# A change to a kernel

A Trainium2 kernel in raw Bass. Each change is traced through the code before it is run; then its result is given, and at the end why.

## The inputs

From the reference program:

~~~python
D_MODEL = 1024
BATCH = 1
SEQ = 256
DEPTH = 1
DEC_BATCH = 8
DEC_SEQ = 8
PAST_LEN = 1024
PAGE_SIZE = 128
HEAD_DIM = 64
N_HEADS = D_MODEL // HEAD_DIM
A_HEADS = N_HEADS // 2
B_HEADS = N_HEADS - A_HEADS
B_KV_HEADS = 2
B_GROUP = B_HEADS // B_KV_HEADS
A_PATTERNS = ((128, 1), (512, 4), (2048, 16))
A_BUF_MAX = 2048
CMP_LEN = 32
CMP_STRIDE = 16
CMP_HID = 256
SEL_BLOCK = 64
SEL_TOPN = 16
WIN = 512
BAND_BLOCK = 128
SEL_QBLOCK = 16
ROPE_THETA = 500000.0
ROT_DIM = HEAD_DIM // 4
ATTN_SCALE = HEAD_DIM ** -0.5
PEER_HEADS = 8
PEER_KEYS = 128
PEER_EXPERTS = PEER_KEYS * PEER_KEYS
PEER_DK = 256
PEER_TOPK = 16
PEER_CHUNK = 256
LN_EPS = 1e-5
DN_ALPHA = (2 * DEPTH) ** 0.25
DN_BETA = (8 * DEPTH) ** -0.25
PROJ_SIZES = (A_HEADS * HEAD_DIM,) * 3 + (B_HEADS * HEAD_DIM,) + (B_KV_HEADS * HEAD_DIM,) * 6 + (3 * B_HEADS,)
PROJ_DIM = sum(PROJ_SIZES)
kernel_name = 'hymba_longnet_nsa_peer'
~~~

The reference program's inputs, by name, type and shape:

~~~text
x_prompt: float32 [1, 256, 1024]
x_sample: float32 [8, 8, 1024]
cache_a_k: float32 [1, 8, 1024, 8, 64]
cache_a_v: float32 [1, 8, 1024, 8, 64]
cache_cmp_k: float32 [1, 80, 128, 2, 64]
cache_cmp_v: float32 [1, 80, 128, 2, 64]
cache_sel_k: float32 [1, 80, 128, 2, 64]
cache_sel_v: float32 [1, 80, 128, 2, 64]
cache_win_k: float32 [1, 8, 512, 2, 64]
cache_win_v: float32 [1, 8, 512, 2, 64]
page_table: int32 [8, 8]
w_in: float32 [1, 1024, 2840]
w_o: float32 [1, 1024, 1024]
cmp_pe_k: float32 [1, 32, 64]
cmp_w1_k: float32 [1, 2048, 256]
cmp_w2_k: float32 [1, 256, 64]
cmp_pe_v: float32 [1, 32, 64]
cmp_w1_v: float32 [1, 2048, 256]
cmp_w2_v: float32 [1, 256, 64]
ln1_g: float32 [1, 1024]
ln1_b: float32 [1, 1024]
ln2_g: float32 [1, 1024]
ln2_b: float32 [1, 1024]
peer_wq: float32 [1, 1024, 2048]
peer_k1: float32 [1, 8, 128, 128]
peer_k2: float32 [1, 8, 128, 128]
peer_u: float32 [1, 16384, 1024]
peer_v: float32 [1, 16384, 1024]
~~~

## The kernel

This version passes the check below. Parts that the changes do not touch are left out, as marked.

~~~python
from contextlib import ExitStack
import numpy as np
import concourse.bass as bass
from concourse import mybir
F32 = mybir.dt.float32
F32R = mybir.dt.float32r
BF16 = mybir.dt.bfloat16
I32 = mybir.dt.int32
U32 = mybir.dt.uint32
ALU = mybir.AluOpType
ACT = mybir.ActivationFunctionType
AX = mybir.AxisListType
class Names:
    pass
P = 128
D = 1024
KD = D // P
SEQ = 256
NB = 8
NT = 8
ROWS = SEQ + NB * NT
TILES = 3
RT = [P, P, NB * NT]
PAST = 1024
HD = 64
HEADS = 8
KVH = 2
G = HEADS // KVH
# ... lines 29 to 41 left out
PAGES = PAST // P
CMP_W1 = 16
NC_S = 63
NC_P = 15
# ... lines 46 to 62 left out
def evac(act, t, s, n):
    if n:
        act.wait_ge(s["evac"], 3 * n)
    for i in range(TILES):
# ... lines 67 to 75 left out
        for dst, a, b in w_places(t, n, i):
            ins = act.activation(dst, src[:, a:b], ACT.Copy)
        ins.then_inc(s["evac"], 1)
def evac_last(ve, t, s, n):
    ve.wait_ge(s["h_low"], n + 1)
    ve.wait_ge(s["evac"], 3 * n + 2)
    for dst, a, b in w_places(t, n, 2):
        ins = ve.scalar_tensor_tensor(dst, t.psum[0:64, 3 * (n % 2) + 2, a:b], 1.0, t.low[:, a:b], ALU.mult, ALU.add)
# ... lines 84 to 90 left out
        mm = pe.transpose(t.psum[:, 6 + g % 2, c * P:c * P + r], t.hr[i][0:r, (4 * y + c) * P:(4 * y + c + 1) * P], t.c0[0:r, 0:r])
# ... lines 92 to 96 left out
def own_lo(ve, t, s, a):
    ve.wait_ge(s["own_hi"], 4)
    for k in range(KVH):
        for x in range(2):
            (dst, src), hi = own_groups(t.xpl, t.rows_turned, a, k, x), own_groups(t.xph, t.rows_turned, a, k, x)[0]
            ins = ve.tensor_tensor(dst, src, hi.bitcast(F32), ALU.subtract)
# ... lines 103 to 129 left out
def project_block(nc, d, t, s):
    with ExitStack() as ctx:
        sb = lambda n, sh, dt=F32: ctx.enter_context(nc.sbuf_tensor(n, sh, dt))
        xT = t.big[:, 0:KD * ROWS].rearrange("p (k n) -> p k n", k=KD)
# ... lines 134 to 203 left out
        def _(act):
# ... lines 205 to 231 left out
            for a in range(2):
                for k in range(KVH):
                    for x in range(2):
                        dst, src = own_groups(t.xph, t.rows_turned, a, k, x)
                        ins = act.activation(dst, src, ACT.Copy)
                ins.then_inc(s["own_hi"], 1)
        @block.vector
        def _(ve):
            cos = lambda i: c0[:, P + HALF * i:P + HALF * (i + 1)]
            sin = lambda i: c0[:, P + HALF * (TILES + i):P + HALF * (TILES + i + 1)]
            def split(u):
                n, x = steps[u]
                c = 2 * WCOLS[n]
                ve.wait_ge(s["w_hi"], u + 1)
                if n == 0:
                    k = slice(2 * x, 2 * x + 2)
                    ve.tensor_tensor(xh[:, k, ROWS:HWC], xT[:, k, SEQ:ROWS], xh[:, k, SEQ:ROWS].bitcast(F32), ALU.subtract)
                    ve.tensor_tensor(xl(2 * x, 2), xT[:, k, 0:SEQ], xh[:, k, 0:SEQ].bitcast(F32), ALU.subtract)
                if u >= 2:
                    ve.wait_ge(s["w_used"], u - 1)
                ve.tensor_tensor(wl[:, u % 2, 0:c], w[u % 3][:, 0:c], wh[:, u % 2, 0:c].bitcast(F32), ALU.subtract).then_inc(s["w_lo"], 1)
            def turn_rope(i):
# ... lines 254 to 263 left out
                for j, (a, b) in enumerate([(x1, cb), (x2, sn), (x2, cb), (x1, sn)]):
                    ins = ve.tensor_tensor(rt[0:r, j], a, b, ALU.mult)
# ... lines 266 to 294 left out
def keep_copy(gp, d, s, c):
    b, x = c // 10, c % 10
    r = slice(32 * (x % 4), 32 * (x % 4 + 1))
    if x < 4:
        dst, src = d.keep_ak[b, r], d.a_k[b, r, :, NT:PAST]
    elif x < 8:
        r = slice(r.start, min(r.stop, P - 1))
        dst, src = d.keep_av[b, r], d.a_v[b, r.start + 1:r.stop + 1]
    elif x == 8:
        dst, src = d.keep_wk[b], d.w_k[b, :, NT:512]
# ... lines 305 to 312 stand in the diff
def load_first_pages(eng, t, d, s, p):
    r = eng.value_load(t.ptab[0:1, p:p + 1], min_val=0, max_val=79)
    eng.dma_start(t.raw[:, :, p], d.cmp_pool[bass.ds(r, 1)].rearrange("o a p n -> p (o a) n")).then_inc(s["cmp_first"], 16)
def load_cmp_pages(eng, t, d, s, u):
    w, a = CMP_U[u]
    for p in range(2 * PAGES):
        r = eng.value_load(t.ptab[0:1, bass.ds(2 * PAGES * w + p, 1)], min_val=0, max_val=79)
        eng.dma_start(t.raw[:, u % 2, p], d.cmp_pool[bass.ds(r, 1), a].rearrange("o p n -> p (o n)")).then_inc(s[f"cmp_pg{u % 2}"], 16)
KINDS = ["A", "cmp", "sel", "win"]
PUNITS = [x for i in range(2) for x in [(i, c, "A") for c in range(4)] + [(i, c, k) for c in range(4) for k in KINDS[1:]]]
NU = len(PUNITS)
# ... lines 324 to 332 left out
NKA, NKW = PAST + NT, 512 + NT
# ... lines 334 to 347 left out
def compress_block(nc, d, t, s):
    with ExitStack() as ctx:
        sb = lambda n, sh, dt=F32: ctx.enter_context(nc.sbuf_tensor(n, sh, dt))
        hid = sb("cmp_hidden", [P, 2, 2, SEG + OWN])
        bias = sb("cmp_bias", [P, 2, 2])
# ... lines 353 to 360 left out
        top = sb("smp_top", [64, NB, 8])
# ... lines 362 to 364 left out
        bank = lambda i: t.psum[:, i]
# ... lines 366 to 370 left out
        hk, TT, OT, ident, ca = t.hk, t.TT, t.OT, t.c0[:, 0:P], t.ca
        units = CMP_U
        NUC = len(units)
        run = [(CMP_SEG, SEG + OWN), (0, OWN + SEG)] + [(CMP_SEG, SEG)] * (NUC - 2)
        first = lambda u: CMP_SEG - run[u][0]
# ... lines 376 to 382 stand in the diff
                return range(max(t - 1, 0), t)
            if t < CHOICE:
                a, n = 8, CHOICE - 9
                return range(a + (STEPS - a) * (t - 9) // n, a + (STEPS - a) * (t - 8) // n)
            return range(0)
        def rows_used(eng, u, j):
            if j < 3:
                eng.wait_ge(s["rows_used"], 3 * u + j + 1)
            else:
                eng.wait_ge(s["cmp_hid"], 2 * u + 2)
        @block.sync
        def _(sp):
# ... lines 395 to 400 left out
            for u in range(2, NUC):
                sp.wait_ge(s["pages_lo"], 4 * (u - 1))
                if u == CMP_KEYS + 2:
                    sp.wait_ge(s["cmp_hid"], 2 * CMP_KEYS)
                    sp.dma_start(t.ka[0], d.a_k[0]).then_inc(s["ld_ka0"], 16)
                    sp.dma_start(t.va[:, 0].rearrange("p j n -> p (j n)"), d.a_v[0]).then_inc(s["ld_v0"], 16)
                load_cmp_pages(sp, t, d, s, u)
                if u == 3:
                    sp.wait_ge(s["gate"], 2)
                    sp.dma_start(d.gate_rows, t.gates[0:RT[2], 2, :]).then_inc(s["out0"], 16)
# ... lines 411 to 413 left out
            sp.wait_ge(s["pages_lo"], 4 * (NUC - 1))
            load_sel_pages(sp, t, d, s, 0)
            sp.wait_ge(s["out_kv"], 16 * 6)
            sp.wait_ge(s["p_scores"], NU)
            sp.wait_ge(s["p_pv"], NU)
# ... lines 419 to 432 stand in the diff
            gp.wait_ge(s["diag_zero"], 2)
            gp.wait_ge(s["turned_out"], 1)
            def q_diag(x):
                i, c, k = PUNITS[last_reader(x)]
                q = {"A": QA0, "cmp": QB0, "win": QR0}[k] + c
                if x >= 4:
                    gp.wait_ge(s["p_scores"], last_reader(x - 4) + 1)
                for e in range(2):
# ... lines 441 to 452 stand in the diff
            gp.wait_ge(s["out0"], 16 * 6)
            gp.wait_ge(s["p_q"], 4)
# ... lines 455 to 459 left out
            for u in range(NUC):
                if u:
                    gp.wait_ge(s["cmp_hid"], 2 * u)
                for j in range(4):
                    if 1 <= u < 5:
                        if j:
                            rows_used(gp, u, j - 1)
                        for x in range(2):
                            keep_copy(gp, d, s, 48 + 8 * (u - 1) + 2 * j + x)
                    for v in prompt_steps(u, j):
# ... lines 470 to 477 stand in the diff
                a = units[u][1]
                S, N = run[u]
# ... lines 480 to 483 left out
                for r in range(2 * j, 2 * j + 2):
                    for h in range(2):
# ... lines 486 to 491 left out
                        if r == 7:
                            mm.then_inc(s["cmp_hid"], 1)
                    if r % 2 and j < 3:
                        mm.then_inc(s["rows_used"], 1)
# ... lines 496 to 498 left out
            def second(u):
# ... lines 500 to 505 left out
                for k in range(KVH):
                    o = slice(k * HD, (k + 1) * HD)
                    parts = [(first(u) + P * k, P, 0)] + ([(own(u) + 16 * k, NC_P, P)] if u == 0 else [])
# ... lines 509 to 512 left out
                    else:
                        parts = [(first(u) + P * k + 64 * b, NC_S, P * b) for b in range(2)] + ([(own(u) + 16 * k, NC_P, 2 * P)] if u == 1 else [])
# ... lines 515 to 518 left out
            def p_scores(u):
# ... lines 520 to 524 left out
                keys = {"A": TT[:, KA0 + c, 0:n], "cmp": t.kc[:, NB, 0:min(n, NC_P)], "sel": TT[:, KS0, 0:n], "win": TT[:, KW0, 0:n]}[k]
# ... lines 526 to 570 left out
            def block_scores():
                pe.wait_ge(s["diag"], 12)
                pe.wait_ge(s["cmp_done"], CMP_KEYS)
                pe.wait_ge(s["p_OT"], NU // 2)
# ... lines 575 to 590 left out
            for u in range(NUC):
                for j in range(4):
# ... lines 593 to 599 stand in the diff
                    prompt(u, j)
            second(NUC - 1)
        @block.scalar
        def _(act):
            def p_exp(u):
                n = prompt_shape(u)[0]
                act.wait_ge(s["p_max"], u + 1)
                for e in range(2):
                    v = pp[:, u % 4, e, 0:n]
                    ins = act.activation(v, v, ACT.Exp, bias=nm[:, 2 * u + e:2 * u + e + 1], accum_out=sm[:, 2 * u + e:2 * u + e + 1])
                ins.then_inc(s["p_exp"], 1)
            def p_out(u):
# ... lines 612 to 617 left out
                act.activation(dst, src, ACT.Copy).then_inc(s["p_turned_out"], 1)
# ... lines 619 to 657 left out
            for u in range(NUC):
                for j in range(4):
                    if u == 0:
# ... lines 661 to 665 left out
                        if j == 1:
                            act.wait_ge(s["evac"], 12)
                            act.activation(t.gates[:, 0:2, :], hk[:, 0:2, HK_GL:HK_W], ACT.Exp, scale=-1.0).then_inc(s["gate_e"], 1)
                            act.activation(t.gates[0:RT[2], 2, :], hk[0:RT[2], 2, HK_GL:HK_W], ACT.Exp, scale=-1.0).then_inc(s["gate_e"], 1)
# ... lines 670 to 677 left out
                    if (u, j) == (NUC - 1, 0):
                        act.wait_ge(s["i_mm"], 2)
                        act.wait_ge(s["diag_zero"], 6)
# ... lines 681 to 690 stand in the diff
            def sample_queries():
                ve.wait_ge(s["diag_zero"], 6)
                ve.wait_ge(s["turned_out"], 8)
                ve.wait_ge(s["turned_act"], 7)
                for c in range(4):
                    for e in range(2):
                        h = slice(e * HD, (e + 1) * HD)
# ... lines 698 to 704 left out
            def p_mask(u):
                i, c, k = PUNITS[u]
                n = prompt_shape(u)[0]
                ve.wait_ge(s["p_scores"], u + 1)
# ... lines 709 to 724 left out
            def p_weigh(u):
# ... lines 726 to 733 left out
                if k != "A":
                    br = KINDS.index(k) - 1
# ... lines 736 to 741 left out
                for e in range(2):
                    v = pp[:, u % 4, e, 0:n]
                    ins = ve.tensor_scalar(v, v, rs[:, 2 * u + e:2 * u + e + 1], None, ALU.mult)
# ... lines 745 to 809 left out
            for u in range(NUC):
                for j in range(4):
# ... lines 812 to 831 left out
                    if u < 2 and j == 3:
                        for h in range(2):
                            ve.wait_ge(s["cmp_hid"], 2 * u + h + 1)
                            c = own(u) + 32
                            ve.tensor_copy(bias[:, u, h:h + 1], ph[h][:, c:c + 1]).then_inc(s["cmp_bias"], 1)
                    if (u, j) == (0, 3):
# ... lines 838 to 844 stand in the diff
            choose()
def attention_block(nc, d, t, s, front):
    with ExitStack() as ctx:
        sb = lambda n, sh, dt=F32: ctx.enter_context(nc.sbuf_tensor(n, sh, dt))
        wk = sb("att_work", [P, 2 * (NKA + SB_COLS)])
        ka = t.ka
        va = t.va
# ... lines 852 to 866 left out
        hk, TT, OT, ident = t.hk, t.TT, t.OT, t.c0[:, 0:P]
        ca, gs = t.ca, t.gs
        bank = lambda i: t.psum[:, i]
        chunk = lambda b, n: 6 * b + n
        @block.sync
        def _(sp):
            wo = t.big[:].rearrange("p (k n) -> p k n", k=KD)
            def keys(b):
                if b < NB:
                    sp.wait_ge(s["s_scores"], chunk(b - 2, 3) + 1)
# ... lines 877 to 885 stand in the diff
                    sp.wait_ge(s["s_pv"], b - 1)
                if b >= 2:
                    sp.dma_start(va[:, q].rearrange("p j n -> p (j n)"), d.a_v[b]).then_inc(s[f"ld_v{q}"], 16)
                    sp.dma_start(vw[:, q].rearrange("p j n -> p (j n)"), d.w_v[b]).then_inc(s[f"ld_v{q}"], 16)
                sp.dma_start(vn[0:NT, q, 0:512], d.o_av[o:o + NT, :]).then_inc(s[f"ld_v{q}"], 16)
                sp.dma_start(vn[0:NT, q, 512:768], d.o_kv[o:o + NT, 256:512]).then_inc(s[f"ld_v{q}"], 16)
# ... lines 892 to 894 left out
            keys(2)
            for b in range(2, NB):
                keys(b + 1)
                if b + 1 < NB:
# ... lines 899 to 904 stand in the diff
                gp.memset(vn[:, q], 0.0).then_inc(s["new_zero"], 1)
            gp.memset(t.TT[:, 11:16:4, 0:P], 0.0).then_inc(s["new_zero"], 1)
            gp.memset(zAn[:], 0.0).then_inc(s["new_zero"], 1)
            for done in front.values():
                gp.sem_clear(done)
        @block.tensor
        def _(pe):
# ... lines 912 to 916 left out
            def scores(b):
# ... lines 918 to 923 left out
                pe.matmul(o[0:64, 16:24], qn[:, 1, b, :], TT[:, KW0, r], start=True, stop=True).then_inc(s["s_scores"], 1)
# ... lines 925 to 956 left out
                    mm = pe.transpose(o[0:NT, 384:512], a[:, PAST:NKA], ident)
                mm.then_inc(s["s_turned"], 1)
# ... lines 959 to 965 stand in the diff
                sel, win, cmp = o[0:64, 2 * P:3 * P], o[64:P, 3 * P:4 * P], o[64:P, P:2 * P]
                for j in range(9):
# ... lines 968 to 989 left out
                pe.transpose(bank(7)[:, P:P + 64], oB[:, b % 2, :], ident[0:64, 0:64]).then_inc(s["s_out_turned"], 1)
            def first_outputs(part):
# ... lines 992 to 998 stand in the diff
            for b in range(NB + 2):
                if b < NB:
# ... lines 1001 to 1015 left out
        def _(act):
# ... lines 1017 to 1025 left out
            def s_out(b, n):
# ... lines 1027 to 1031 left out
                if n < 2:
                    ins = act.activation(zA[:, q, 4 * n:4 * n + 4, :].rearrange("p j r -> p (j r)"), o, ACT.Copy)
                elif n == 2:
                    ins = act.activation(TT[:, 8 + 4 * q:10 + 4 * q, 0:256], o.rearrange("p (e n) -> p e n", e=2), ACT.Copy)
                else:
# ... lines 1037 to 1040 left out
                    ins = act.activation(zAn[0:NT, q, :], o[0:NT, 384:512], ACT.Copy)
                ins.then_inc(s["s_turned_out"], 1)
            def s_OT(b):
# ... lines 1044 to 1046 left out
                for e in range(2):
                    h = slice(e * HD, (e + 1) * HD)
                    act.activation(OT[h, 0:4, r], o[h, 0:P].rearrange("p (c q) -> p c q", c=4)[:, :, e * NT:(e + 1) * NT], ACT.Copy)
                    ins = act.activation(OT[h, 4:8, r], o[h, P:P + 64].rearrange("p (k g q) -> p k g q", k=KVH, g=G)[:, e], ACT.Copy)
# ... lines 1051 to 1119 left out
TOPK = 16
# ... lines 1121 to 1126 left out
class Norm:
# ... lines 1128 to 1131 left out
    def moments(self, ve, i, halves=None):
# ... lines 1133 to 1174 left out
    def scale(self, act, i):
        act.wait_ge(self.s["ln_fac"], 2 * (self.turn(i) + 1))
        mv, y = self.mv[0:RT[i], i, :], self.y(i)[:, LEFT[self.first + i]:D]
        act.activation(y, y, ACT.Identity, scale=mv[:, 2:3], bias=mv[:, 3:4]).then_inc(self.s["ln_scaled"], 1)
# ... lines 1179 to 1185 left out
EARLY, EARLY_R, EARLY_X, EARLY_T = 32, 15, 12, 14
# ... lines 1187 to 1190 left out
def early_hidden(pe, t, s, n, u):
    if n >= 2:
        pe.wait_ge(s["hp_out"], n - 1)
    for k in range(KD):
        mm = pe.matmul(t.psum[:, 5 + 2 * (n % 2), 0:SEQ], u[:, k * P:(k + 1) * P], t.xT[:, k, 0:SEQ], start=(k == 0), stop=(k == KD - 1))
    mm.then_inc(s["hp_mm"], 1)
# ... lines 1197 to 1205 left out
def route_block(nc, d, t, s):
    with ExitStack() as ctx:
        sb = lambda n, sh, dt=F32: ctx.enter_context(nc.sbuf_tensor(n, sh, dt))
        wo = t.big[:].rearrange("p (k n) -> p k n", k=KD)
# ... lines 1210 to 1214 left out
        xT = t.xT
# ... lines 1216 to 1219 left out
        ixf = sb("top_idxf", [P, 2, 4, TOPK])
# ... lines 1221 to 1233 left out
        gT = sb("gates_turned", [P, SEQ])
# ... lines 1235 to 1240 left out
        OT, x1, ident = t.OT, t.x1, t.c0[:, 0:P]
        bank = lambda i: t.psum[:, i]
# ... lines 1243 to 1276 left out
        def _(pe):
            def early(n):
                pe.wait_ge(s[f"ld_p{n % 4}"], 16 * (n // 4 + 1))
                early_hidden(pe, t, s, n, t.big[:, n % 4 * D:(n % 4 + 1) * D])
# ... lines 1281 to 1416 left out
                    gp.tensor_tensor(t.x1l[:], xT[:, :, 0:SEQ], t.x1h[:].bitcast(F32), ALU.subtract).then_inc(s["x_lo"], 1)
        @block.vector
        def _(ve):
# ... lines 1420 to 1457 left out
                ve.tensor_copy(ixf[:, q], ix[:, q]).then_inc(s["ixf"], 1)
# ... lines 1459 to 1483 left out
            def after(ins):
                step[0] += 1
                ins.then_inc(s["split"], 1)
                ve.wait_ge(s["split"], step[0])
# ... lines 1488 to 1493 left out
            for i in range(2):
# ... lines 1495 to 1497 left out
                ve.tensor_copy(gT[:, r], bank(i)[:, P:2 * P]).then_inc(s["id_out"], 1)
            ve.wait_ge(s["id_out"], 2)
            after(ve.tensor_copy(ii[:, 0, :], cT[:]))
            after(ve.tensor_scalar(ii[:, 1, :], ii[:, 0, :], 7, None, ALU.logical_shift_right))
            after(ve.tensor_copy(t.i1[:], ii[:, 1, :]))
# ... lines 1503 to 1511 stand in the diff
BIG_IOTA = BIG_HG + 4 * SEQ
UN = 4
UP = 8
NS = NB * NT
def expert_block(nc, d, t, s):
    with ExitStack() as ctx:
        sb = lambda n, sh, dt=F32: ctx.enter_context(nc.sbuf_tensor(n, sh, dt))
# ... lines 1519 to 1522 left out
        ln = t.big[:, 4 * D:6 * D].rearrange("p (s n) -> p s n", s=2)
        uh, ul = sb("u_hi", [P, 2, D], F32R), sb("u_lo", [P, 2, D], F32R)
        with ExitStack() as only:
            A = only.enter_context(nc.sbuf_tensor("gated_i1", [P, 2, GT, P], F32))
            up = only.enter_context(nc.sbuf_tensor("early_u", [P, 2, D], F32))
        vh, vl = sb("v_hi", [P, 2, D], F32R), sb("v_lo", [P, 2, D], F32R)
        hg = t.big[:, BIG_HG:BIG_HG + 2 * SEQ].rearrange("p (s n) -> p s n", s=2)
# ... lines 1530 to 1535 stand in the diff
        none = sb("none", [P, 512], BF16)
        h4 = sb("sample_h4", [P, UN])
        hs = sb("sample_h", [P, 64])
        half_sums = t.OT[:].rearrange("p k n -> p (k n)")
        acc, low = half_sums[:, 0:D], half_sums[0:64, D:2 * D]
# ... lines 1541 to 1543 left out
        bank = lambda i: t.psum[:, i]
# ... lines 1545 to 1549 left out
        x1h, x1l = t.x1h, t.x1l
        GROUPS, STEPS = SEQ // GRP, GRP // GT
# ... lines 1552 to 1557 stand in the diff
        def _(sp):
            def load_u(n, p, m):
                sp.wait_ge(s["u_lo"], n - 1)
# ... lines 1561 to 1567 left out
            def load_h(e, m):
                sp.dma_start(t.hp[:, m], d.early[bass.ds(e, 1)].rearrange("a p r -> p (a r)")).then_inc(s[f"ld_h{m}"], 16)
            sp.wait_ge(s["hp_mm"], EARLY_R)
            load_early(sp, d, t, s, EARLY_R + 3)
            for m in range(2):
                sp.wait_ge(s["hp_mm"], EARLY_R + m + 2)
                sp.dma_start(us[:, m], d.peer_u[m + 1]).then_inc(s[f"ld_u{m}"], 16)
            for m in range(2):
                sp.wait_ge(s["hp_mm"], EARLY_R + m + 4)
# ... lines 1577 to 1612 left out
        def _(pe):
            pe.sem_inc(s["c_mm"], 2)
            pe.sem_inc(s["y_mm"], 1)
            def product1(n, q):
                pe.wait_ge(s["u_lo"], n + 1)
                pe.wait_ge(s["gelu"], n)
                for k in range(KD):
                    kc = slice(k * P, (k + 1) * P)
# ... lines 1621 to 1624 left out
            def product2(p, q):
                pe.wait_ge(s["hw_lo"], p + 3)
                pe.wait_ge(s["v_lo"], p + 1)
                parts = ((hwh, vh), (hwh, vl), (hwl, vh))
                for i in range(2):
                    r = slice(i * P, (i + 1) * P)
                    for x, h in [(x, h) for x in range(3) for h in range(2)]:
                        a, b = parts[x]
                        mm = pe.matmul(bank(2 * i + h), a[:, q, r], b[:, q, 512 * h:512 * (h + 1)], start=False, stop=False, skip_group_check=True)
                mm.then_inc(s["y_mm"], 1)
# ... lines 1635 to 1656 stand in the diff
                    for k in range(KD):
                        kc = slice(k * P, (k + 1) * P)
                        pe.matmul(H[:, 0:SEQ], uh[:, 0, kc], x1h[:, k, :], start=(k == 0), stop=False)
                        pe.matmul(H[:, 0:SEQ], uh[:, 0, kc], x1l[:, k, :], start=False, stop=False)
                        mm = pe.matmul(H[:, 0:SEQ], ul[:, 0, kc], x1h[:, k, :], start=False, stop=(k == KD - 1))
                    mm.then_inc(s["h_mm"], 1)
            product1(1, 1)
            pe.wait_ge(s["zero"], 1)
            pe.wait_ge(s["W_out"], GROUPS * STEPS + 2)
# ... lines 1666 to 1696 left out
        def _(act):
            act.sem_inc(s["W_out"], 2)
            act.sem_inc(s["ld_h0"], 16)
            act.sem_inc(s["ld_h1"], 16)
            def u_hi(q, w):
                act.wait_ge(s[f"ld_u{q}"], w)
                act.activation(uh[:, q], us[:, q], ACT.Copy).then_inc(s["u_hi"], 1)
            def v_hi(p, q):
                act.wait_ge(s[f"ld_v2{q}"], (p - q) * 8 + 16)
                act.wait_ge(s["y_mm"], p + 1)
                act.activation(vh[:, q], vs[:, q], ACT.Copy).then_inc(s["v_hi"], 1)
            def W_out(c, g, r, q):
                act.wait_ge(s["c_mm"], c + 3)
                act.activation(W[:, g % 2, :, bass.ds(r, GT)], slot(q).rearrange("p (r j) -> p j r", j=NE), ACT.Copy)\
                  .then_inc(s["W_out"], 1)
            def hidden(n, q):
                act.wait_ge(s["h_mm"], n + 1)
                act.activation(hg[:, q], H[:, 0:SEQ], ACT.Gelu_apprx_tanh).then_inc(s["gelu"], 1)
# ... lines 1715 to 1734 stand in the diff
                if left > 1:
                    v_hi(p, q)
                act.wait_ge(s["hw"], p + 3)
                act.activation(hwh[:, q, :], hw[:, q, :], ACT.Copy).then_inc(s["hw_hi"], 1)
                m = plain(k) % 2
                if k % 4 and left > 2 + (k % 4 > 1):
                    u_hi(m, (n - m) * 8 + 32)
                if not half and k % 4 == UN - 1:
                    act.wait_ge(s["dots"], p + (DOTS0 + 1))
                    act.activation(hs[:, bass.ds(i * UP + (DOTS0 + k - 3), UN)], h4[:], ACT.Copy).then_inc(s["dots_kept"], 1)
# ... lines 1745 to 1750 left out
            for half in range(2):
                if half:
                    act.wait_ge(s["dots_kept"], 2 * FIRST + 1)
                    act.activation(hs[:], hs[:], ACT.Gelu_apprx_tanh).then_inc(s["n_gelu"], 1)
# ... lines 1755 to 1767 left out
        def _(ve):
            ve.memset(none[:], 0.0).then_inc(s["zero"], 1)
            ve.wait_ge(s["iota_in"], 16)
            ve.sem_inc(s["hw"], 2)
            ve.sem_inc(s["hw_lo"], 2)
            def onehots(c, q):
# ... lines 1774 to 1783 stand in the diff
                ve.wait_ge(s["u_hi"], n + 1)
                ve.tensor_tensor(ul[:, q], us[:, q], uh[:, q].bitcast(F32), ALU.subtract).then_inc(s["u_lo"], 1)
            def v_lo(p, q):
                ve.wait_ge(s["v_hi"], p + 1)
                ve.tensor_tensor(vl[:, q], vs[:, q], vh[:, q].bitcast(F32), ALU.subtract).then_inc(s["v_lo"], 1)
# ... lines 1789 to 1803 stand in the diff
                ve.scalar_tensor_tensor(acc, gr[:, x], hs[:, bass.ds(m, 1)], acc, ALU.mult, ALU.add).then_inc(s["values"], 1)
            def body(i, p, k, n, half, left=NE):
# ... lines 1806 to 1811 left out
                else:
                    ve.wait_ge(s["gelu_p"], i * 2 + (2 * FIRST * half + k // 4 + 1))
# ... lines 1814 to 1817 left out
                ve.tensor_tensor(hw[:, q, P:SEQ].rearrange("p (g r) -> p g r", g=2), src[:, P:SEQ].rearrange("p (g r) -> p g r", g=2),
                                 W[:, :, bass.ds(p, 1), :].rearrange("p g a r -> p g (a r)"), ALU.mult).then_inc(s["hw"], 1)
# ... lines 1820 to 1822 left out
                ve.tensor_tensor(hwl[:, q], hw[:, q], hwh[:, q].bitcast(F32), ALU.subtract).then_inc(s["hw_lo"], 1)
# ... lines 1824 to 1832 left out
            ve.sem_inc(s["dots_kept"], 1)
# ... lines 1834 to 1838 left out
                    ve.tensor_tensor(hs[:], hs[:], t.sg[:], ALU.mult).then_inc(s["values"], 1)
# ... lines 1840 to 1864 left out
        def _(gp):
            def gather_u(m):
                gp.indirect_dma_start(gr[:, m % UN, :], None, d.peer_u_rows, bass.IndirectOffsetOnAxis(t.uix[:, m:m + 1], 0))\
                  .then_inc(s[f"ld_g{m % UN}"], 16)
            def gather_v(m):
# ... lines 1870 to 1876 stand in the diff
                    for m in range(UN):
                        gather_u(m)
                if n >= EARLY_R + 6 and n % 2 == 0:
                    m = UN + (n - EARLY_R - 6) // 2
                    gp.wait_ge(s["dots"], m - UN + 1)
                    gather_u(m)
            for m in range(m + 1, 64):
                gp.wait_ge(s["dots"], m - UN + 1)
                gather_u(m)
            for m in range(64):
                if m < UN:
                    gp.wait_ge(s["dots"], 60 + m + 1)
                else:
                    gp.wait_ge(s["values"], m - UN + 2)
# ... lines 1891 to 1895 left out
def constants():
# ... lines 1897 to 1908 left out
    for i in range(2):
        n = P * (i + 1)
        dist = (np.arange(P) + P * i)[:, None] - np.arange(n)[None, :]
# ... lines 1912 to 1917 left out
    dist = 512 + tt - np.arange(NKW)[None, :]
# ... lines 1919 to 1927 left out
def layouts(x):
    a = {n: np.asarray(v) for n, v in x.items()}
    out = constants()
    rows = np.concatenate([a["x_prompt"].reshape(SEQ, D), a["x_sample"].reshape(NB * NT, D)])
# ... lines 1932 to 1934 left out
    cut = np.cumsum([0, 512, 512, 512, 512] + [128] * 6 + [24])
    qa, ka, va, qb, kc, vc, ks, vs, kw, vw, gl = [w[:, cut[i]:cut[i + 1]] for i in range(11)]
# ... lines 1937 to 1949 left out
    wo = a["w_o"][0]
    wo = np.concatenate([wo[0:512], wo[512:].reshape(HEADS, HD, D)[pair].reshape(512, D)])
# ... lines 1952 to 1968 left out
FRONT_SEMS = """x_in0 x_in1 x_in2 x_in3 w_hi w_lo w_used h_low proj w_in0 w_in1 w_in2 c0 w1k w1v w1_hi w1_lo w2 idle warm own_hi own_lo pages_hi pages_lo rows_used cmp_first evac roped out0 out_kv gate gate_e gate_a
turned turned_out turned_act rope_c cmp_pg0 cmp_pg1 cmp_bias cmp_turn cmp_hid cmp_gelu cmp_second cmp_done""".split()
SEMS = """s_turned ptab ca gs ld_ka0 ld_ka1 ld_pg0 ld_pg1 ld_pg2 ld_v0 ld_v1 kept diag p_scores p_masked p_max p_cmax p_csum p_exp p_rec p_fac
p_turned p_turned_out p_pv diag_zero p_q p_weighed p_OT s_scores s_read s_max s_exp s_rec s_fac s_turned_out s_pv
s_sel_used new_zero s_branch s_normed s_out_turned s_OT i_pc i_mm i_dve i_sel i_pen ld_wo0 ld_wo1 ld_xr ld_ky ld_wq0 ld_wq1 ld_wq2
# ... lines 1974 to 1982 stand in the diff
        s = {n: ctx.enter_context(nc.semaphore(n)) for n in SEMS}
        t = Names()
        t.psum = ctx.enter_context(nc.psum_tensor("psum", [P, 8, 512], F32))
        t.c0 = sb("c0", [P, C0_W])
        t.OT = sb("OT", [P, KD, ROWS])
        with ExitStack() as place:
            t.w1h = place.enter_context(nc.sbuf_tensor("w1_hi", [P, 2, 4096], F32R))
        t.big = sb("big", [P, KD * D])
# ... lines 1991 to 1995 left out
        t.kc = ab("kc", [P, NB + 1, NC_S])
# ... lines 1997 to 1999 left out
        t.gs = ab("gates_ht", [64, NB, 3])
# ... lines 2001 to 2004 left out
        t.va = t.wide[:].rearrange("p q (j n) -> p q j n", j=8)
# ... lines 2006 to 2014 left out
        rows = t.OT[:].rearrange("p k n -> p (k n)")
# ... lines 2016 to 2032 left out
                t.xl = place.enter_context(nc.sbuf_tensor("x_lo", [P, KD, SEQ], F32R))
                t.xh = place.enter_context(nc.sbuf_tensor("x_hi", [P, KD, HWC], F32R))
# ... lines 2035 to 2044 left out
        s.update({n: ctx.enter_context(nc.semaphore(n)) for n in LATE_SEMS})
        t.x1 = sb("x1", [P, TILES, D])
        t.xT = sb("x1T", [P, KD, ROWS])
        t.hp = sb("early_hidden", [P, 2, SEQ])
        t.x1h, t.x1l = sb("x1_hi", [P, KD, SEQ], F32R), sb("x1_lo", [P, KD, SEQ], F32R)
        t.i1 = sb("i1", [P, SEQ])
        t.i2 = sb("i2", [P, SEQ])
        t.gt = sb("gates_of", [P, SEQ])
# ... lines 2053 to 2058 stand in the diff
    import concourse.bacc as bacc
    from concourse.bass_utils import run_bass_kernel_spmd
    nc = bacc.Bacc("TRN2", target_bir_lowering=False, num_devices=1)
# ... lines 2062 to 2067 left out
    d.gate_rows = nc.dram_tensor("gate_rows", (NB * NT, 24), F32, kind="Internal").ap()
    d.gate_w = nc.dram_tensor("gate_w", (NE, P, P), F32, kind="Internal").ap()
    d.early = nc.dram_tensor("early_hidden_of", (EARLY, P, SEQ), F32, kind="Internal").ap()
# ... lines 2071 to 2075 left out
    kc, vc, vs, vw = [o["o_kv"][:, P * i:P * (i + 1)] for i in range(4)]
# ... lines 2077 to 2079 left out
    a_v = o["keep_av"].reshape(1, NB, PAST - NT, HEADS, HD)
# ... lines 2081 to 2087 left out
~~~

## The check

Each version is built for the chip and then run in the instruction-level simulator with its race detector on. The run must end, and the outputs must be finite and agree with the reference within bounds. A version can fail by a data race, a semaphore race, a deadlock, NaN or inf, wrong values, a read of memory that it has not written, or a refusal by the build. The simulator fills memory that was never written with NaN and refuses most reads of bytes that still belong to an earlier tile.

## Change 1, to the kernel above

~~~diff
--- before.py
+++ after.py
@@ -305,8 +305,8 @@
     else:
         dst, src = d.keep_wv[b], d.w_v[b, 2:P]
     gp.dma_start(dst, src).then_inc(s["kept"], 16)
-def load_sel_pages(eng, t, d, s, b):
-    for p in range(PAGES):
+def load_sel_pages(eng, t, d, s, b, places=range(PAGES)):
+    for p in places:
         r = eng.value_load(t.ptab[0:1, b * PAGES + p:b * PAGES + p + 1], min_val=0, max_val=79)
         eng.dma_start(t.pages[b % 3][:, p].rearrange("p a n -> p (a n)"),
                       d.sel_pool[bass.ds(r, 1)].rearrange("a p n -> p (a n)")).then_inc(s[f"ld_pg{b % 3}"], 16)
@@ -376,7 +376,7 @@
         own = lambda u: CMP_OWN[u] - run[u][0]
         last_reader = lambda x: [v for v in range(NU) if prompt_queries(v) == x][-1]
         STEPS = NU + 4
-        CHOICE = 4 * (NUC - 2) + 1
+        CHOICE = 4 * (NUC - 2) + 2
         def prompt_steps(u, j):
             t = 4 * u + j
             if t < 9:
@@ -419,14 +419,10 @@
             for x in range(2):
                 sp.dma_start(t.vw[:, x].rearrange("p j n -> p (j n)"), d.w_v[x]).then_inc(s[f"ld_v{x}"], 16)
             sp.dma_start(t.ka[1], d.a_k[1]).then_inc(s["ld_ka1"], 16)
-            load_sel_pages(sp, t, d, s, 2)
             sp.wait_ge(s["pages_lo"], 4 * NUC)
             load_sel_pages(sp, t, d, s, 1)
-            wo = t.big[:].rearrange("p (k n) -> p k n", k=KD)
-            for j in range(4):
-                rows_used(sp, NUC - 1, j)
-                sp.dma_start(t.va[:, 1, 2 * j:2 * j + 2].rearrange("p j n -> p (j n)"), d.a_v[1][:, 1024 * j:1024 * (j + 1)]).then_inc(s["ld_v1"], 16)
-                sp.dma_start(wo[:, 4 + j], d.w_o[:, 4 + j]).then_inc(s["ld_wo1"], 16)
+            sp.wait_ge(s["cmp_hid"], 2 * NUC)
+            sp.dma_start(t.va[:, 1].rearrange("p j n -> p (j n)"), d.a_v[1]).then_inc(s["ld_v1"], 16)
         @block.gpsimd
         def _(gp):
             gp.memset(qd[:], 0.0).then_inc(s["diag_zero"], 1)
@@ -441,12 +437,6 @@
                     h = slice(e * HD, (e + 1) * HD)
                     ins = gp.tensor_copy(qd[h, x % 4, e, :], TT[h, q, P * i:P * i + P])
                 ins.then_inc(s["p_q"], 1)
-            def gates_by_head(heads):
-                gp.wait_ge(s["out0"], 16 * 7)
-                for br in range(3):
-                    rows = d.gate_rows.rearrange("(b t) (r h) -> r h t b", t=NT, r=3)[br]
-                    for h in heads:
-                        gp.dma_start(t.gs[h * NT:(h + 1) * NT, :, br], rows[h], allow_slow_non_contiguous=True).then_inc(s["gs"], 16)
             for x in range(4):
                 q_diag(x)
             gp.wait_ge(s["turned"], len(TURNS))
@@ -470,8 +460,11 @@
                         for x in range(4, 3 * NU // 4):
                             if last_reader(x - 4) == v:
                                 q_diag(x)
-                    if u == 5:
-                        gates_by_head(range(HEADS // 4 * j, HEADS // 4 * (j + 1)))
+            gp.wait_ge(s["out0"], 16 * 7)
+            for br in range(3):
+                rows = d.gate_rows.rearrange("(b t) (r h) -> r h t b", t=NT, r=3)[br]
+                for h in range(HEADS):
+                    gp.dma_start(t.gs[h * NT:(h + 1) * NT, :, br], rows[h], allow_slow_non_contiguous=True).then_inc(s["gs"], 16)
         @block.tensor
         def _(pe):
             def hidden(u, j):
@@ -593,7 +586,7 @@
                     hidden(u, j)
                     if u and j == 0:
                         second(u - 1)
-                    if (u, j) == (NUC - 2, 1):
+                    if (u, j) == (NUC - 2, 2):
                         block_scores()
                     if u == NUC - 1 and j < 3:
                         (block_turn, block_sums, head_sums)[j]()
@@ -681,10 +674,14 @@
                         act.activation(pcT[0:NC_S].rearrange("p b r -> p (b r)"), bank(5)[0:NC_S, :], ACT.Copy).then_inc(s["i_pc"], 1)
                     if (u, j) == (NUC - 1, 1):
                         vc_out(NUC - 2)
-                    if (u, j) == (NUC - 2, 1):
+                    if (u, j) == (NUC - 2, 2):
                         act.wait_ge(s["i_pc"], 2)
                         act.activation(pc[:], pc[:], ACT.Exp).then_inc(s["i_pc"], 1)
                     prompt(u, j)
+                    if 4 * u + j >= CHOICE and 4 * u + j < CHOICE + 4:
+                        if 4 * u + j == CHOICE:
+                            act.wait_ge(s["p_scores"], NU)
+                        load_sel_pages(act, t, d, s, 2, range(2 * (4 * u + j - CHOICE), 2 * (4 * u + j - CHOICE) + 2))
             vc_out(NUC - 1)
         @block.vector
         def _(ve):
@@ -838,7 +835,7 @@
                         gates()
                     if 1 <= u < NUC - 1 and j == 0:
                         compressed(u - 1)
-                    if (u, j) == (NUC - 2, 1):
+                    if (u, j) == (NUC - 2, 2):
                         block_weights()
                     prompt(u, j)
             importance()
@@ -877,9 +874,11 @@
                     sp.dma_start(ka[b % 2], d.a_k[b]).then_inc(s[f"ld_ka{b % 2}"], 16)
                     sp.dma_start(kw[:, b % 2], d.w_k[b]).then_inc(s[f"ld_ka{b % 2}"], 16)
                 else:
-                    sp.wait_ge(s["s_scores"], chunk(b - 2, 3) + 1)
-                    for k in range(0, 4, 2):
-                        sp.dma_start(wo[:, k:k + 2], d.w_o[:, k:k + 2]).then_inc(s["ld_wo0"], 16)
+                    x = b - NB
+                    if x == 0:
+                        sp.wait_ge(s["s_scores"], chunk(b - 2, 3) + 1)
+                    for k in range(4 * x, 4 * x + 4, 2):
+                        sp.dma_start(wo[:, k:k + 2], d.w_o[:, k:k + 2]).then_inc(s[f"ld_wo{x}"], 16)
             def vals(b):
                 q, o = b % 2, SEQ + NT * b
                 if b >= 2:
@@ -899,6 +898,7 @@
                     sp.wait_ge(s["s_sel_used"], b - 1)
                     load_sel_pages(sp, t, d, s, b + 1)
                 vals(b)
+            keys(NB + 1)
         @block.gpsimd
         def _(gp):
             for q in range(2):
@@ -959,7 +959,7 @@
             def values(b):
                 q = b % 2
                 pe.wait_ge(s["s_turned_out"], 4 * b + 4)
-                pe.wait_ge(s[f"ld_v{q}"], 64 * (b // 2 + 1) + 48 * q)
+                pe.wait_ge(s[f"ld_v{q}"], 64 * (b // 2 + 1))
                 if b >= 2:
                     pe.wait_ge(s["s_normed"], b - 1)
                 o = bank(5 + q)
@@ -992,7 +992,7 @@
                 if part == 0:
                     pe.wait_ge(s["s_read"], chunk(NB - 1, 4) + 1)
                 wo = t.big[:].rearrange("p (k n) -> p k n", k=KD)
-                pe.wait_ge(s[f"ld_wo{part}"], 32 if part == 0 else 64)
+                pe.wait_ge(s[f"ld_wo{part}"], 32)
                 for h in range(2):
                     for k in range(4 * part, 4 * part + 4):
                         pe.matmul(bank(h), OT[:, k, 0:P], wo[:, k, 512 * h:512 * (h + 1)], start=(k == 0), stop=(k == KD - 1))
@@ -1503,9 +1503,11 @@
             after(ve.tensor_scalar(ii[:, 1, :], ii[:, 0, :], P - 1, None, ALU.bitwise_and))
             after(ve.tensor_copy(t.i2[:], ii[:, 1, :]))
             after(ve.tensor_copy(t.gt[:], gT[:]))
+            after(ve.tensor_scalar(t.ngt[:], gT[:], -1.0, None, ALU.mult))
 NE = 128
 GT = 8
 GRP = 64
+BY_ACT = 2
 HWC = TILES * P
 assert ROWS + RT[2] == HWC
 BIG_HG = 6 * D
@@ -1530,6 +1532,7 @@
         hw = t.big[:, BIG_HG + 2 * SEQ:BIG_HG + 4 * SEQ].rearrange("p (s n) -> p s n", s=2)
         hwh, hwl = sb("gated_hi", [P, 2, SEQ], F32R), sb("gated_lo", [P, 2, SEQ], F32R)
         E = t.OT[:].rearrange("p k n -> p (k n)")[:, 0:2 * GT * NE].rearrange("p (s r j) -> p s r j", s=2, r=GT)
+        dist = t.OT[:].rearrange("p k n -> p (k n)")[:, 2 * GT * NE:2 * GT * NE + 2 * BY_ACT * P].rearrange("p (s r j) -> p s r j", s=2, r=BY_ACT)
         iof = t.big[:, BIG_IOTA:BIG_IOTA + P]
         gr = sb("gathered", [P, 4, D])
         junk = sb("products", [P, D], BF16)
@@ -1552,6 +1555,7 @@
         NU = NE - EARLY
         POS = NE // UP
         DOTS0, FIRST = 8, 7
+        SPLIT = [n for n in range(EARLY_R + 4, EARLY) if n % 2]
         def plain(k):
             return 3 * (k // 4) + k % 4 - 1
         @block.sync
@@ -1635,22 +1639,37 @@
             def gate_rows(c, q):
                 out = slot(q)
                 pe.wait_ge(s["onehot"], c + 1)
+                pe.wait_ge(s["onehot_act"], c + 1)
                 pe.wait_ge(s["W_out"], c + 1)
                 for r in range(GT):
                     mm = pe.matmul(out[:, r * NE:(r + 1) * NE], A[:, q, r, :], E[:, q, r, :], start=True, stop=True)
                 mm.then_inc(s["c_mm"], 1)
-            def early(n):
-                if n < EARLY_R + 4:
+            def early(n, parts):
+                if n in SPLIT:
+                    x = SPLIT.index(n)
+                    pe.wait_ge(s["hp_lo"], x + 1)
+                elif n < EARLY_R + 4:
                     pe.wait_ge(s[f"ld_p{n % 4}"], 16 * (n // 4 + 1))
-                    early_hidden(pe, t, s, n, t.big[:, n % 4 * D:(n % 4 + 1) * D])
+                    u = t.big[:, n % 4 * D:(n % 4 + 1) * D]
                 else:
                     pe.wait_ge(s[f"ld_e{n % 2}"], 16 * ((n - EARLY_R - 4) // 2 + 1))
-                    early_hidden(pe, t, s, n, up[:, n % 2])
-            early(EARLY_R)
+                    u = up[:, n % 2]
+                pe.wait_ge(s["hp_out"], n - 1)
+                out = bank(5 + 2 * (n % 2))[:, 0:SEQ]
+                for k in parts:
+                    kc = slice(k * P, (k + 1) * P)
+                    if n in SPLIT:
+                        pe.matmul(out, uh[:, 1, kc], x1h[:, k, :], start=(k == 0), stop=False)
+                        pe.matmul(out, uh[:, 1, kc], x1l[:, k, :], start=False, stop=False)
+                        mm = pe.matmul(out, ul[:, 1, kc], x1h[:, k, :], start=False, stop=(k == KD - 1))
+                    else:
+                        mm = pe.matmul(out, u[:, kc], t.xT[:, k, 0:SEQ], start=(k == 0), stop=(k == KD - 1))
+                if parts[-1] == KD - 1:
+                    mm.then_inc(s["hp_mm"], 1)
+            early(EARLY_R, range(KD))
             for g in range(GROUPS):
                 for c in range(STEPS * g, STEPS * (g + 1)):
-                    if c % 2 == 0:
-                        early(EARLY_R + 1 + c // 2)
+                    early(EARLY_R + 1 + c // 2, range(KD // 2 * (c % 2), KD // 2 * (c % 2 + 1)))
                     gate_rows(c, c % 2)
                 if g == 1:
                     pe.wait_ge(s["u_lo"], 1)
@@ -1715,20 +1734,47 @@
             def hidden_early(e, m):
                 act.wait_ge(s[f"ld_h{m}"], (e - m) * 8 + 16)
                 act.activation(t.hp[:, m], t.hp[:, m], ACT.Gelu_apprx_tanh).then_inc(s["gelu_p"], 1)
+            def early_hi(n):
+                x = SPLIT.index(n)
+                act.wait_ge(s[f"ld_e{n % 2}"], 16 * ((n - EARLY_R - 4) // 2 + 1))
+                if x:
+                    act.wait_ge(s["hp_mm"], n - 1)
+                act.activation(uh[:, 1], up[:, n % 2], ACT.Copy).then_inc(s["hp_hi"], 1)
+            def gated(c, q):
+                if c >= 2:
+                    act.wait_ge(s["c_mm"], c + 1)
+                for x in range(BY_ACT):
+                    r = c * GT + GT - BY_ACT + x
+                    ins = act.activation(dist[:, q, x], iof, ACT.Abs, bias=t.i1[:, r:r + 1], scale=-1.0)
+                ins.then_inc(s["act_dist"], 1)
+                act.wait_ge(s["act_dist"], c + 1)
+                for x in range(BY_ACT):
+                    r = c * GT + GT - BY_ACT + x
+                    ins = act.activation(A[:, q, GT - BY_ACT + x], dist[:, q, x], ACT.Relu, bias=t.gt[:, r:r + 1], scale=t.ngt[:, r:r + 1])
+                ins.then_inc(s["onehot_act"], 1)
+            act.wait_ge(s["iota_in"], 16)
+            for c in range(2):
+                gated(c, c)
             for n in (EARLY_R - 1, EARLY_R):
                 early_out(act, d, t, s, n)
             for g in range(GROUPS):
                 if g >= 2:
                     act.wait_ge(s[f"st_w{g - 2}"], 64)
                 for c in range(STEPS * g, STEPS * (g + 1)):
+                    W_out(c, g, GT * (c % STEPS), c % 2)
+                    if c + 2 < GROUPS * STEPS:
+                        gated(c + 2, c % 2)
                     if c % 2 == 0:
+                        if EARLY_R + 2 + c // 2 in SPLIT:
+                            early_hi(EARLY_R + 2 + c // 2)
+                    else:
                         early_out(act, d, t, s, EARLY_R + 1 + c // 2)
-                    W_out(c, g, GT * (c % STEPS), c % 2)
                 if g == 0:
                     u_hi(0, 16)
-                    u_hi(1, 16)
                 if g == 1:
                     hidden(0, 0)
+            act.wait_ge(s["hp_mm"], EARLY)
+            u_hi(1, 16)
             hidden_early(0, 0)
             def body(i, p, k, n, half, left=NE):
                 q = k % 2
@@ -1774,10 +1820,14 @@
                 ve.wait_ge(s["c_mm"], c + 1)
                 ve.tensor_tensor(E[:, q], iof.unsqueeze(1).broadcast_to([P, GT, NE]),
                                  t.i2[:, bass.ds(c * GT, GT)].unsqueeze(2).broadcast_to([P, GT, NE]), ALU.is_equal)
-                for r in range(GT):
+                for r in range(GT - BY_ACT):
                     one = bass.ds(c * GT + r, 1)
                     ins = ve.tensor_scalar(A[:, q, r], iof, t.i1[:, one], t.gt[:, one], ALU.is_equal, ALU.mult)
                 ins.then_inc(s["onehot"], 1)
+            def early_lo(n):
+                x = SPLIT.index(n)
+                ve.wait_ge(s["hp_hi"], x + 1)
+                ve.tensor_tensor(ul[:, 1], up[:, n % 2], uh[:, 1].bitcast(F32), ALU.subtract).then_inc(s["hp_lo"], 1)
             def dot(m, x, out):
                 ve.tensor_tensor_reduce(junk[:], gr[:, x], t.x1[:, 2, :], 1.0, 0.0, ALU.mult, ALU.add, out).then_inc(s["dots"], 1)
             def u_lo(n, q):
@@ -1789,15 +1839,16 @@
             ve.wait_ge(s["x1_twice"], 16)
             for g in range(GROUPS):
                 for x in range(2):
-                    with ve.Fori(0, STEPS // 4) as i:
-                        for q in range(2):
-                            onehots(i * 2 + (STEPS * g + STEPS // 2 * x + q), q)
+                    for c in range(STEPS * g + STEPS // 2 * x, STEPS * g + STEPS // 2 * (x + 1)):
+                        if c % 2 == 0 and EARLY_R + 1 + c // 2 in SPLIT:
+                            early_lo(EARLY_R + 1 + c // 2)
+                        onehots(c, c % 2)
                     m = 2 * g + x
                     ve.wait_ge(s[f"ld_g{m % 4}"], 16 * (m // 4 + 1))
                     dot(m, m % 4, hs[:, m:m + 1])
                 if g == 1:
                     u_lo(0, 0)
-                    u_lo(1, 1)
+            u_lo(1, 1)
             def add_value(m, x):
                 ve.wait_ge(s[f"ld_g{x}"], (m - x) * 4 + 16 * 17)
                 ve.wait_ge(s["values"], m + 1)
@@ -1870,7 +1921,9 @@
                 gp.indirect_dma_start(gr[:, m % UN, :], None, d.peer_v.rearrange("a p n -> (a p) n"), bass.IndirectOffsetOnAxis(t.vix[:, m:m + 1], 0))\
                   .then_inc(s[f"ld_g{m % UN}"], 16)
             for n in range(EARLY_R + 4, EARLY):
-                if n >= EARLY_R + 6:
+                if n - 2 in SPLIT:
+                    gp.wait_ge(s["hp_lo"], SPLIT.index(n - 2) + 1)
+                elif n >= EARLY_R + 6:
                     gp.wait_ge(s["hp_mm"], n - 1)
                 gp.dma_start(up[:, n % 2], d.peer_u[4 * early_place(n)]).then_inc(s[f"ld_e{n % 2}"], 16)
                 if n == EARLY_R + 5:
@@ -1974,9 +2027,9 @@
 ld_wq3 ln_sum ln_st ln_mean ln_var ln_root ln_fac ln_scaled ln_lg
 ln_l ln_rg ln_r bei pr128 pair pair_v bf g_sub g_exp g_den g_fin id_eq id_mul id_sum
 id_turn id_out split y_done ld_u0 ld_u1 ld_v20 ld_v21 ld_ln2 y_low u_hi u_lo v_hi v_lo h_mm gelu hw hw_hi hw_lo y_mm c_mm
-W_out onehot zero iota_in st_y""".split()
-LATE_SEMS = """top topr topb top2 ixf be ber beb o_mm x_turn x_out x_hi x_lo q_mm q_out sc_mm sc_out x1_twice ld_g0 ld_g1 ld_g2 ld_g3 dots dots_kept n_gelu values st_w0 st_w1 ld_w0 ld_w1
-ld_p0 ld_p1 ld_p2 ld_p3 ld_e0 ld_e1 hp_mm hp_out st_h0 st_h1 ld_h0 ld_h1 gelu_p""".split()
+W_out zero iota_in st_y""".split()
+LATE_SEMS = """onehot onehot_act act_dist top topr topb top2 ixf be ber beb o_mm x_turn x_out x_hi x_lo q_mm q_out sc_mm sc_out x1_twice ld_g0 ld_g1 ld_g2 ld_g3 dots dots_kept n_gelu values st_w0 st_w1 ld_w0 ld_w1
+ld_p0 ld_p1 ld_p2 ld_p3 ld_e0 ld_e1 hp_mm hp_hi hp_lo hp_out st_h0 st_h1 ld_h0 ld_h1 gelu_p""".split()
 def build(nc, d, upto=9):
     with ExitStack() as ctx:
         sb = lambda n, sh, dt=F32: ctx.enter_context(nc.sbuf_tensor(n, sh, dt))
@@ -2053,6 +2106,7 @@
         t.uix = sb("u_rows_of", [P, 64], I32)
         t.vix = sb("v_rows_of", [P, 64], I32)
         t.sg = sb("sample_gates", [P, 64])
+        t.ngt = sb("gates_negated", [P, SEQ])
         route_block(nc, d, t, s)
         expert_block(nc, d, t, s)
 def kernel(**inputs):
~~~

### Trace

1. The diff, hunk by hunk.
   - `load_sel_pages` gains `places`.
   - `CHOICE` goes from 4*(NUC-2)+1 to +2.
   - Sync: drops page set 2, the four-part `va[:,1]` load and the `w_o` loads; one `va[:,1]` load now follows `cmp_hid` 2*NUC.
   - GpSimd: the gate loads move to the tail of the block.
   - PE, ACT and DVE: the (NUC-2, 1) items move to (NUC-2, 2).
   - ACT: issues page set 2 in four pairs (`ld_pg2`).
   - `keys`: loads both halves of `wo`; `keys(NB + 1)` is added. `values` and `first_outputs` get new thresholds.
   - Route: adds `t.ngt`.
   - Expert: adds `dist`, `SPLIT`, split `early`, `gated`, `early_hi`, `early_lo`; `u_hi(1)` and `u_lo(1)` move; DVE loop is unrolled; the gpsimd wait changes.
   - Semaphores: `onehot` moves to LATE_SEMS; `onehot_act`, `act_dist`, `hp_hi`, `hp_lo` are new. SBUF: `gates_negated` is 256 fp32 = 1 KiB per partition.

2. Counts on `ld_v1`. Before: compress had one `vw` load (16) and four `va` loads (64), then two `vn` loads (32): 112 = 64+48. Now 16+16+32 = 64 for b=1, and 64 more for each later odd b. `64 * (b // 2 + 1)` gives 64, 128, 192, 256. These close.

3. `ld_wo0` and `ld_wo1`. `keys(b)` with b=8 gives x=0, k=0 and 2: two loads, 32. `keys(9)` gives x=1, k=4 and 6: 32 on `ld_wo1`. The loop b=2..7 calls keys(3)..keys(8), and the added call is keys(9). `first_outputs` waits 32 for each. Does keys(9) need a wait of its own? It follows x=0 on the same queue after `s_scores >= chunk(6,3)+1`. It writes columns 4096..8191 of `t.big`. In the old code those columns were written in the compress block after the last hidden unit, so nobody in the attention block uses that half. Whether `t.ka` or pages lie in the lower half is left out, but the upper half was already free earlier.

4. Page set 2 from ACT. `t.ptab` is read with `value_load` on ACT. Do the destination pages overlap something? The old load on sync came after `p_scores >= NU`, `p_pv >= NU` and `pages_lo >= 4*(NUC-1)`. The new one waits only `p_scores >= NU` at step CHOICE, after `prompt(u, j)` of ACT. Steps CHOICE..CHOICE+3 with NUC units: CHOICE = 4*NUC-6, so steps up to 4*NUC-3, that is (NUC-2,2), (NUC-2,3), (NUC-1,0), (NUC-1,1). All four pairs are issued, places 0..7: eight loads, 128 on `ld_pg2`, as before.
   Can ACT deadlock on `p_scores >= NU` at step CHOICE? `prompt_steps` for t < CHOICE spreads n = CHOICE-9 steps from t=9 to CHOICE-1; the last has end a+(STEPS-a)=STEPS. All steps are done by t = CHOICE-1, so PE issues the last score before its step CHOICE. No cycle. No `p_pv` wait stands at the load itself. Which buffer holds pages[2] is in omitted lines; ACT's `p_out` and the `p_exp` precede the load on ACT's stream. If `pages[2]` held the `pp` buffers, the transposes read them first and ACT's evacuation follows. The placement is not printed.
   Is `ptab` loaded before ACT reads it? Its wait on sync is in omitted code. The `cmp_pg` pages whose completion PE and ACT consumed came from ptab, so a chain exists.

5. `block_scores` at (NUC-2, 2): PE waits `cmp_done >= CMP_KEYS` and `p_OT >= NU//2`. ACT and DVE moved by the same step. With CHOICE = 4*(NUC-2)+2, step (NUC-2,1) still runs prompt work, and (NUC-2,2) is the first free step. Consistent.

6. Gates on gpsimd. `gates_by_head` had run in u == 5 over j; total 24 loads, 384 on `gs`. Now 3*8 = 24 loads, 384. The wait `out0 >= 16*7` needs the sync `gate_rows` store at u == 3. It closes.

7. Removed `wo` in compress: `ld_wo1` is now incremented only in attention. A clear of front semaphores concerns FRONT_SEMS, and `ld_wo1` is in SEMS. Fine.

8. Route: `ngt = -1 * gT` through `after`, which waits on `split`. ACT in the next block reads it after the block boundary, as with `gt`.

9. SPLIT = odd n in 19..31 = 19,21,23,25,27,29,31. GROUPS = 256/64 = 4, STEPS = 8, so c = 0..31. PE `early(16 + c//2)`, halves by c%2, n = 16..31. Buffers `up[:, n%2]`; `ld_e1` for n=19 wants 16*((0)//2+1)=16, for n=21 32. For even n=20: (1)//2+1 = 1. Good.
   `early_hi` on ACT at even c with 17+c//2 in SPLIT: n=19 at c=4, n=31 at c=28. For n=19 PE uses it at c=6. `early_lo` on DVE at even c with 16+c//2 in SPLIT: n=19 at c=6, before onehots(6). PE `early(19)` at c=6 needs `hp_lo >= 1`. ACT at c=4 has done W_out(4), which needs gate_rows(4). No cycle.

10. WAR on `uh[:,1]`: `early_hi(21)` waits `hp_mm >= 20`, so early 0..19 are done. n=19's matmul is the 20th. Good; x index 0 has no predecessor except earlier uses before the block. `ul[:,1]`: early_lo(21) after `hp_hi >= 2`, which followed hp_mm. Good. `up[:,1]` refill: gpsimd waits `hp_lo >= index+1`; the `hp_hi` read by ACT precedes `hp_lo`. Good. For n=20 (n-2=18, not in SPLIT, 20 < 21) no wait: first use. n=22: `hp_mm >= 21` means 20 done. n=21: n-2=19, hp_lo 1. Good.

11. Does `uh[:, 1]` at the end hold together? ACT waits `hp_mm >= 32` then `u_hi(1, 16)`. `u_hi` increments: u_hi(0) gives 1, u_hi(1) gives 2. DVE `u_lo(0,0)` waits 1 and `u_lo(1,1)` waits 2, after its loop. PE at g==1 waits `u_lo >= 1`. `product1(1,1)` waits 2. Sync `load_u` waits `u_lo`. All rise monotonically.

12. `early` PSUM banks 5 and 7 for odd. `hp_out >= n-1` for n=16 is 15: outs 0..14. ACT order: early_out(14), early_out(15) first: `early_out(EARLY_R-1)` = 14 and EARLY_R = 15. Then at odd c, early_out(16 + c//2). PE early(17) at c=2 needs hp_out 16, i.e. outputs 0..15. Good. early(18) at c=4 needs 17, output 16 issued by ACT at c=1 after W_out(1) and gated(3). gated(3) waits `c_mm >= 4`.
   `c_mm` starts with `pe.sem_inc(s["c_mm"], 2)`, so c_mm >= 4 means gate_rows 0 and 1 done. Good. `W_out(c)` waits c+3: gate_rows(c). `W_out` has an initial 2 as well, and PE `gate_rows(c)` waits c+1. Good.

13. `gated(c, q)` for c >= 2 waits c+1: c_mm 2 + (c-1) = rows up to c-2 done. `dist` in slot q: written by ACT, previously read by ACT Relu of c-2, for which `onehot_act` is incremented but ACT has no direct wait. PE's gate_rows(c-2) waited `onehot_act >= c-1`, so c_mm carries the order. Good. Its RAW is closed by `act_dist >= c+1`.

14. `dist` memory: OT columns 2048 to 2048+512 = 2560; OT has 8*320 = 2560 columns. It fits. Do `acc`/`low` (0..2047) overlap E only? They are later uses as before. Who else uses OT columns 2048..2559 at this time? Nothing printed. Values: |i1 - j| integer; relu(gt - gt*dist) gives gt at 0, and 0 at 1 exactly, negative beyond, provided gt >= 0. Gates are softmax results, nonnegative. One fused rounding keeps dist=1 at zero.
    Are Abs and Relu in every table set: the Trainium skill says such cheap functions appear in each set as filler.

15. `act.wait_ge(iota_in, 16)`: iof is in `t.big` at BIG_IOTA. DVE also waits it. `i1` is written in the route block. `A` is in the `only` stack placed as before. Does a block boundary order ACT's first write to `dist` against reads of OT in route? Yes, as for E.

16. DVE's Python loop replaces `Fori`; `i*2+...` becomes c directly. `bass.ds(c * GT, GT)` with ints works. DVE `onehots(c)` waits `c_mm >= c+1`: c=0 meets 2. The dropped Fori also leaves code larger, no correctness effect.
    `t.i1[:, r:r+1]` as bias and `ngt` as scale are [128,1] pointers, legal on ACT.

17. Semaphores: PE's `hp_mm` continues from 15 (route) so values n+1 hold. `onehot` moves to late, adding four names; the count is: FRONT about 54, SEMS about 120, LATE about 55, near 230, while lines left out include more names. LATE_SEMS replace cleared FRONT ones presumably, so capacity was arranged and `onehot` moved for it.

18. Sync `va[:, 1]` load after `cmp_hid >= 2*NUC`: `t.va` lies over `t.wide`, whose last use is hidden(NUC-1). Stronger than before. ACT's read or DVE's read of the same bytes precede the matmul. Closed.

19. Weighing: counts all balance. The riskiest new accesses are the ACT page loads into `pages[2]` without a `p_pv` wait at the load itself, whose placement is unprinted, and `uh[:, 1]` reuse, closed by `act.wait_ge(s["hp_mm"], n - 1)`. At ACT step CHOICE the final `prompt` work has been issued, and p_scores NU was the guard. The forecast is a pass with residual risk in the page placement.

Verdict before the run: it passes the check (chance of passing: 66 in 100).

### Result

The version passed the check. It also gave the right result on a Trainium2 chip.

## Why change 1 passed

A near version deadlocked:

~~~text
DeadlockException: Deadlock detected!
simulate(): machine quiescent with 17 timeline(s) still parked — deadlock:
  core 0 I-10946: parked on SemWait { wait: SyncWait { sync_type: semaphore, id: 216, ant_name: Some("hp_mm"), wait_mode: sem_ge_imm, wait_value: Some(32), wait_reg: None }, receive_overhead_ns: 4 }
  core 0 I-11670: parked on SemWait { wait: SyncWait { sync_type: semaphore, id: 188, ant_name: Some("u_hi"), wait_mode: sem_ge_imm, wait_value: Some(2), wait_reg: None }, receive_overhead_ns: 7 }
[cut]
~~~

From that version to this one:

~~~diff
--- before.py
+++ after.py
@@ -1773,7 +1773,7 @@
                     u_hi(0, 16)
                 if g == 1:
-                    act.wait_ge(s["hp_mm"], EARLY)
-                    u_hi(1, 16)
                     hidden(0, 0)
+            act.wait_ge(s["hp_mm"], EARLY)
+            u_hi(1, 16)
             hidden_early(0, 0)
             def body(i, p, k, n, half, left=NE):
@@ -1849,5 +1849,5 @@
                 if g == 1:
                     u_lo(0, 0)
-                    u_lo(1, 1)
+            u_lo(1, 1)
             def add_value(m, x):
                 ve.wait_ge(s[f"ld_g{x}"], (m - x) * 4 + 16 * 17)
~~~

The riskiest place is the hand-over of `uh[:, 1]` and `ul[:, 1]`, used first for the split early products and then for `u_hi(1, 16)` and `u_lo(1, 1)`. `act.wait_ge(s["hp_mm"], EARLY)` needs all 32 early products. In this version it stands after ACT's loop over c = 0..31.

PE finishes `early(31)` at c = 31. That needs `hp_lo` 7, hence `early_hi(31)`, which ACT issues at c = 28, and `hp_out` 30, whose last increment is ACT's `early_out(29)` at c = 27. `gate_rows` also needs ACT's `W_out` and `gated`. All of these precede the wait on ACT's stream.

The near version placed the wait at `g == 1`, after c = 15. ACT then waited for products that needed its own work of c = 16 and later. The message shows a wait for `hp_mm` 32, which matches that line, and one for `u_hi` 2, which matches DVE's `u_lo(1, 1)` at `g == 1`, before `onehots(16)`. Moving both calls behind the loops removes the cycle.

The deciding rule comes from the code: each engine's stream is in order, so a wait may not stand before work on which it depends. The simulator and chip runs both passed this version. The near version was not run on a chip.

The trace in hindsight. Steps 9, 10 and 12 decided it: they close the split products' dependencies and buffer reuse. Step 11 quotes the moved wait but ends at "All rise monotonically"; it never tests the wait's place against ACT's loop, the point on which the near version failed.

Step 3 is false: "after the last hidden unit". The old loads for j = 0..2 followed `rows_used` inside that unit; only j = 3 waited for `cmp_hid`.

Step 17 is false: "FRONT about 54" is 45, and "LATE about 55" is 48. The SEMS list is printed whole, partly in the kernel and partly in the diff: it holds 103 names, not "about 120". The three lists hold 196 names, not "near 230", and no left-out line adds a name to them. The word "presumably" marks a guess.

Step 4's placement of `pages[2]` and the source of ACT's `ptab` order also rest on left-out lines. The passes show no fault there, without naming the protecting line.

To carry over. When a buffer is shared by an early phase and a later one, check that the wait for the early phase's full count stands on its engine's stream after every instruction that this count depends on, and that other engines' waits on the later phase do too.
